# A change to a kernel

A Trainium2 kernel in Tile. Each change is traced through the code before it is run; then its result is given, and at the end why.

## The inputs

From the reference program:

~~~python
D_MODEL = 1024
BATCH = 1
SEQ = 512
DEPTH = 1
CTX_LEN = 256
GRID_W = 64
N_MIXERS = 3
LAYER_TYPES = tuple(i % N_MIXERS for i in range(DEPTH))
N_ATTN = LAYER_TYPES.count(0)
N_S5 = LAYER_TYPES.count(1)
N_HG = LAYER_TYPES.count(2)
DA_HEADS = 8
DA_HEAD_DIM = 64
DA_V_DIM = 2 * DA_HEAD_DIM
Q_BLOCK = 128
ROPE_THETA = 10000.0
S5_GROUP = 16
S5_GROUPS = D_MODEL // S5_GROUP
S5_STATE = 64
HG_HEADS = 8
HG_KEY = D_MODEL // HG_HEADS
HG_VAL = D_MODEL // HG_HEADS
HG_CHUNK = 32
PEER_HEADS = 8
PEER_NKEYS = 128
PEER_EXPERTS = PEER_NKEYS * PEER_NKEYS
PEER_QDIM = 256
PEER_TOPK = 16
PEER_BLOCK = 128
LN_EPS = 1e-5
RMS_EPS = 1e-6
DN_ALPHA = (2 * DEPTH) ** 0.25
DN_BETA = (8 * DEPTH) ** -0.25
kernel_name = "hybrid_diffattn_s5_hgrn2_peer_dit"
F32 = jnp.float32
~~~

The reference program's inputs, by name, type and shape:

~~~text
x: float32 [1, 512, 1024]
c: float32 [1, 1024]
ctx: float32 [1, 256, 1024]
c_ctx: float32 [1024]
ada_w: float32 [1, 1024, 6144]
ada_b: float32 [1, 6144]
ln_g: float32 [1, 2, 1024]
ln_b: float32 [1, 2, 1024]
da_w_in: float32 [1, 1024, 3072]
da_w_out: float32 [1, 1024, 1024]
da_lam_q: float32 [1, 2, 64]
da_lam_k: float32 [1, 2, 64]
da_subln: float32 [1, 128]
s5_lam_re: float32 [0, 2, 64, 64]
s5_lam_im: float32 [0, 2, 64, 64]
s5_log_dt: float32 [0, 2, 64]
s5_b_re: float32 [0, 2, 64, 64, 16]
s5_b_im: float32 [0, 2, 64, 64, 16]
s5_c_re: float32 [0, 2, 64, 16, 64]
s5_c_im: float32 [0, 2, 64, 16, 64]
s5_d: float32 [0, 1024]
s5_w_glu: float32 [0, 1024, 2048]
hg_w_in: float32 [0, 1024, 5120]
hg_w_out: float32 [0, 1024, 1024]
hg_norm: float32 [0, 1024]
hg_lb: float32 [1, 1024]
peer_wq: float32 [1, 1024, 2048]
peer_keys: float32 [1, 2, 128, 128]
peer_u: float32 [1, 16384, 1024]
peer_v: float32 [1, 16384, 1024]
~~~

## The kernel

This version passes the check below. Parts that the changes do not touch are left out, as marked.

~~~python
import math
from contextlib import ExitStack
import numpy as np
import concourse.bass as bass
import concourse.tile as tile
from concourse import mybir
F32 = mybir.dt.float32
FR = mybir.dt.float32r
BF = mybir.dt.bfloat16
HF = mybir.dt.float16
I32 = mybir.dt.int32
U32 = mybir.dt.uint32
AF = mybir.ActivationFunctionType
OP = mybir.AluOpType
AX = mybir.AxisListType
PSUM = bass.MemoryType.PSUM
D = 1024
T = 512
C = 256
S = T + C
KB = D // 128
H = 8
NT = T // 128
E = 16384
TK = 16
DT = 3
TD = DT * 128
SPILL = 48
WITH_CHOICE = {DT: (10, 0), 0: (11, 3), 1: (14, 3), 2: (9, 3)}
WITH_GATES = (2, 2)
HOLD = 3
CH = 16
OB = (2, 1, 2, 2)
GA = 1
GS = 2.0 ** 15
AHEAD = 6
TM = 5
QT = 1
LAST = 0.2
EARLY = 5
EARLY_AT, EARLY_FOR, READY_FOR, LATE_AT = 7.8, 1.4, 0.4, 9.25
GATES_AT = 7.9
SCALE = 8.0
WARM = 28
ADA_FROM = 0.55
ALPHA = 2.0 ** 0.25
LAM_INIT = 0.8 - 0.6 * math.exp(0.0)
def timed(units, start, length=1.0):
    total = max(sum(u[0] for u in units), 1e-9)
    out, done = [], 0.0
    for u in units:
        out.append((start + length * (done + 0.5 * u[0]) / total, u))
        done += u[0]
    return out
def interleave(*streams):
    at = [0] * len(streams)
    late = None
    while True:
        left = [i for i, s in enumerate(streams) if at[i] < len(s)]
        if not left:
            break
        i = min(left, key=lambda i: streams[i][at[i]][0])
        u = streams[i][at[i]][1]
        emit, after = u[1:3]
# ... lines 65 to 76 left out
    def __init__(self, net, engine):
        self.net, self.engine = net, engine
    def __getattr__(self, name):
        def call(*args, **kwargs):
            ins = getattr(self.engine, name)(*args, **kwargs)
            self.net.pin(ins, ins)
            return ins
        return call
class Net:
    def __init__(self, tc, a, out, dump=None, stop=None):
        self.tc, self.nc, self.a, self.out = tc, tc.nc, a, out
        self.dump = dump or {}
        self.stop = stop
    def build(self):
        with ExitStack() as es:
            self.es = es
            tc = self.tc
            self.cp = es.enter_context(tc.tile_pool(name="cp", bufs=1))
# ... lines 95 to 110 left out
    def debug(self, name, ap):
        if name in self.dump:
            self.nc.sync.dma_start(self.dump[name], ap)
    def hi_lo(self, hi, lo, src, lo_engine=None, hi_engine=None):
        nc = self.nc
        (hi_engine or nc.scalar).activation(hi, src, AF.Copy)
        return (lo_engine or nc.vector).tensor_tensor(lo, src, hi.bitcast(F32), op=OP.subtract)
    def mm3(self, out, pairs, first=True, last=True):
        nc = self.nc
        n = len(pairs)
        for i, (lh, ll, rh, rl) in enumerate(pairs):
            ins = nc.tensor.matmul(out, lh, rh, start=first and i == 0, stop=False)
            begun = begun if i else ins
            nc.tensor.matmul(out, lh, rl, start=False, stop=False)
            ins = nc.tensor.matmul(out, ll, rh, start=False, stop=last and i == n - 1)
        return begun, ins
    def rsqrt_newton(self, y, v, tmp, vector=None):
        V = vector or self.nc.vector
        V.scalar_tensor_tensor(tmp, y, -0.5, y, op0=OP.mult, op1=OP.mult)
        V.tensor_tensor(tmp, tmp, v, op=OP.mult)
        V.scalar_tensor_tensor(y, tmp, 1.5, y, op0=OP.add, op1=OP.mult)
    def consts(self):
        nc, a, cp = self.nc, self.a, self.cp
        self.cT = cp.tile([128, KB, 2], F32, name="cT")
        nc.scalar.dma_start(self.cT, a["cT"])
        self.ident = cp.tile([128, 128], F32, name="ident")
        nc.scalar.dma_start(self.ident, a["ident"])
        self.sml = cp.tile([128, 72], F32, name="sml")
# ... lines 139 to 141 left out
        self.ones = cp.tile([128, 1], F32, name="ones")
        nc.vector.memset(self.ones, 1.0)
        self.modc = cp.tile([128, 32], F32, name="modc")
        self.cols = cp.tile([128, 3, KB], F32, name="cols")
        self.idle = cp.tile([128, 256], BF, name="idle")
        self.sub02 = cp.tile([128, 1], F32, name="sub02")
        nc.vector.tensor_scalar(self.sub02, self.subln, 1.0 - LAM_INIT, None, op0=OP.mult)
    def attention(self):
        nc, a, tc = self.nc, self.a, self.tc
        self.dram = self.es.enter_context(tc.tile_pool(name="dram", bufs=1, space=bass.MemoryType.DRAM))
        op = self.onpool = tc.alloc_tile_pool(name="on", bufs=1, side="right")
        one = lambda x: op.tile([128, T], x, name="osc", bufs=H + 1)
# ... lines 154 to 156 left out
        self.s0 = op.tile([128, NT, H], F32, name="s0")
        wp = self.wpool = tc.alloc_tile_pool(name="wp", bufs=1, side="right", reuse_waits="tile")
        up = tc.alloc_tile_pool(name="up", bufs=1, side="right")
        uh = up.tile([128, KB, S], FR, name="uh")
        ul = up.tile([128, KB, S], FR, name="ul")
        cosT = up.tile([128, T], F32, name="cosT")
        sinT = up.tile([128, T], F32, name="sinT")
        es = ExitStack()
        WU, RAW, BANKS = {}, {}, {}
        def load(key):
            for k in range(len(RAW), min(key + 1, 24 + H)):
                RAW[k] = (self.wh.tile([128, KB, 128], F32, name="w7") if k == 23 + H else
                          wp.tile([128, KB, 128], F32, name="wraw", bufs=2))
                src = a["w_qkv"][k] if k < 24 else a["w_out"][(k - 24) * 128:(k - 23) * 128, :]
                self.loaded = (nc.sync if k < 3 else nc.scalar).dma_start(RAW[k].rearrange("p a b -> p (a b)"), src)
        def split(key):
            for k in range(len(WU), min(key + 1, 24)):
                load(k)
                hi = wp.tile([128, KB, 128], FR, name="whi", bufs=3)
                lo = wp.tile([128, KB, 128], FR, name="wlo", bufs=3)
                self.hi_lo(hi, lo, RAW[k])
                WU[k] = (hi, lo)
        self.pw = tc.alloc_tile_pool(name="pw", bufs=1, space=PSUM, reuse_waits="tile")
        qkv_bank = self.long_bank = lambda: self.pw.tile([128, 512], F32, name="qkv", bufs=3)
        FIRST = [(0, T, C), (0, 0, T), (1, 0, T)]
        with tc.tile_pool(name="st", bufs=1) as st, tc.tile_pool(name="stp", bufs=1, space=PSUM) as sp:
            SY = Pinned(self, nc.sync)
            idle = self.idle
            nc.vector.memset(idle, 0.0)
            rest = sp.tile([128, 512], F32, name="rest")
            keep = lambda n: self.keep(rest, n)
            keep(WARM)
            sT = st.tile([128, KB, 2], F32, name="sT")
            nc.scalar.activation(sT, self.cT, AF.Silu)
            sc = st.tile([128, KB, 4], FR, name="sc")
            self.hi_lo(sc[:, :, :2], sc[:, :, 2:], sT)
            xT = st.tile([128, KB, T], F32, name="xT")
            cxT = st.tile([128, KB, C], F32, name="cxT")
            md = st.tile([128, 2, KB, 2], F32, name="md")
            base = st.tile([128, 2, KB], F32, name="base")
            nc.vector.tensor_copy(base[:, 0], self.adab[:, :KB])
            nc.vector.tensor_scalar(base[:, 1], self.adab[:, KB:2 * KB], 1.0, None, op0=OP.add)
            V, A, PE = self.V, self.A, self.T
            AW, MP, HL = {}, {}, {}
            def columns(g):
                AW[g] = st.tile([128, KB, 2, 128], F32, name="aw", bufs=4)
                SY.dma_start(AW[g].rearrange("p a b c -> p (a b c)"), a["ada_a"][g])
            def tokens(g):
                SY.dma_start(xT[:, g], a["xT"][:, g])
                SY.dma_start(cxT[:, g], a["cxT"][:, g])
            def weights(key):
                load(key)
                self.pin(self.loaded, self.loaded)
            def parted(key):
                hi = wp.tile([128, KB, 128], FR, name="whi", bufs=3)
                lo = wp.tile([128, KB, 128], FR, name="wlo", bufs=3)
                self.hi_lo(hi, lo, RAW[key], V, A)
                WU[key] = (hi, lo)
            def split_columns(g, i):
                ah = st.tile([128, 4, 256], FR, name="ah", bufs=4)
                al = st.tile([128, 4, 256], FR, name="al", bufs=4)
                self.hi_lo(ah, al, AW[g][:, 4 * i:4 * i + 4].rearrange("p a b c -> p a (b c)"), V, A)
                HL[g, i] = ah, al
            def gains(g, i):
                if i == 0:
                    MP[g] = sp.tile([128, 512], F32, name="mp", bufs=2)
                ah, al = HL[g, i]
                for k in range(4):
                    kb = 4 * i + k
                    for r in (ah, al):
                        PE.matmul(MP[g][:4, :256], sc[:, kb], r[:, k], start=kb == 0 and r is ah,
                                  stop=kb == KB - 1 and r is al)
            def modulate(g):
                ms = st.tile([4, 256], F32, name="ms", bufs=2)
                mt = sp.tile([128, 2, 4], F32, name="mt", bufs=2)
                A.activation(ms, MP[g][:4, :256], AF.Copy)
                for f in range(2):
                    PE.transpose(mt[:, f], ms[:, f * 128:(f + 1) * 128], self.ident[:4, :4])
                at = md[:, :, g]
                V.tensor_tensor(at, mt[:, :, 0:2], base[:, :, g, None].to_broadcast([128, 2, 2]), op=OP.add)
                V.tensor_tensor(at, at, mt[:, :, 2:4], op=OP.add)
            def inputs(g):
                for c, src, ts in ((0, xT, slice(0, T)), (1, cxT, slice(T, S))):
                    uf, bias, scale = src[:, g], md[:, 0, g, c:c + 1], md[:, 1, g, c:c + 1]
                    A.activation(uh[:, g, ts], uf, AF.Identity, bias=bias, scale=scale)
                    if c:
                        A.activation(uf, uf, AF.Identity, bias=bias, scale=scale)
                    else:
                        V.tensor_scalar(uf, uf, scale, bias, op0=OP.mult, op1=OP.add)
                    V.tensor_tensor(ul[:, g, ts], uf, uh[:, g, ts].bitcast(F32), op=OP.subtract)
            def sums(g, *which):
                for i in which:
                    key, lo, m = FIRST[i]
                    if g == 0:
                        BANKS[i] = qkv_bank()
                    hi_, lo_ = WU[key]
                    self.pin(*self.mm3(BANKS[i][:, :m], [(hi_[:, g], lo_[:, g], uh[:, g, lo:lo + m], ul[:, g, lo:lo + m])],
                                       first=g == 0, last=g == KB - 1))
# ... lines 255 to 297 left out
        ap = es.enter_context(tc.tile_pool(name="ap", bufs=1, reuse_waits="tile"))
        pq = es.enter_context(tc.tile_pool(name="pq", bufs=1, space=PSUM, reuse_waits="tile"))
        sbc = ap.tile([128, D], F32, name="sbc")
        nc.sync.dma_start(sbc, a["c_row"].to_broadcast([128, D]))
        lamt = ap.tile([128, 4, 64], F32, name="sq")
        nc.sync.dma_start(lamt, a["lam"].rearrange("(o a) d -> o a d", o=1).to_broadcast([128, 4, 64]))
        def weigh_second():
            nc.scalar.activation(sbc, sbc, AF.Silu)
            ls = ap.tile([128, 4], F32, name="ls")
            for c in range(2):
                nc.vector.scalar_tensor_tensor(lamt[:, c], lamt[:, c], 1.0, lamt[:, 2 + c], op0=OP.mult, op1=OP.mult,
                                               accum_out=ls[:, c:c + 1])
            nc.scalar.activation(ls[:, 2:4], ls[:, 0:2], AF.Exp)
            nc.vector.tensor_sub(ls[:, 0:1], ls[:, 3:4], ls[:, 2:3])
            nc.vector.tensor_scalar(self.nlam, ls[:, 0:1], -LAM_INIT, None, op0=OP.add)
        self.nlam = self.cp.tile([128, 1], F32, name="nlam")
        KS, QS, VT = {}, {}, {}
        def proj_units(R, name, key, lo, n, parts, pre, after):
            def part(i):
                def go():
                    if i == 0:
                        if pre:
                            pre()
                        split(key)
                        R[name] = qkv_bank()
                    if i == parts - 1:
                        load(key + 3)
# ... lines 325 to 335 left out
        def rope(ps, kf):
            sw = ap.tile([128, T], F32, name="sw")
            for r in range(4):
                nc.scalar.activation(sw[32 * r:32 * r + 32], ps[32 * (r ^ 1):32 * (r ^ 1) + 32], AF.Copy)
            nc.vector.tensor_tensor(kf, ps, cosT, op=OP.mult)
            nc.vector.tensor_tensor(sw, sw, sinT, op=OP.mult)
            return sw
        def qkv_units(h):
# ... lines 344 to 348 left out
            R = {}
            def k_lat_post():
                kf = R["kf"] = ap.tile([128, T], F32, name="kf")
                R["sw"] = rope(R["k"], kf)
            def k_lat_post2():
                kh = R["kh"] = R.get("kh") or ap.tile([128, 2, S], FR, name="kh")
                kf = R["kf"]
                nc.vector.tensor_tensor(kf, kf, R["sw"], op=OP.add)
                self.hi_lo(kh[:, 0, :T], kh[:, 1, :T], kf)
            def k_ctx_part():
                kh = R["kh"] = R.get("kh") or ap.tile([128, 2, S], FR, name="kh")
                self.hi_lo(kh[:, 0, T:], kh[:, 1, T:], R["c"][:, :C])
            def k_ctx_post():
                k_ctx_part()
                k_send()
            def k_send():
                kh = R["kh"]
                for c in range(2):
                    ks = KS[h, c] = ap.tile([128, S], FR, name="ks", bufs=4)
                    for g in range(2):
                        nc.sync.dma_start(ks[64 * g:64 * g + 64].bitcast(F32), kh[64 * c:64 * c + 64, g].bitcast(F32))
            def q_post():
                qf = R["qf"] = ap.tile([128, T], F32, name="kf")
                R["sw"] = rope(R["q"], qf)
            def q_post2():
                qh = ap.tile([128, 2, S], FR, name="kh")
                qf = R["qf"]
                nc.vector.tensor_tensor(qf, qf, R["sw"], op=OP.add)
                nc.scalar.activation(qh[:, 0, :T], qf, AF.Copy, scale=0.125)
                nc.vector.scalar_tensor_tensor(qh[:, 1, :T], qf, 0.125, qh[:, 0, :T].bitcast(F32),
                                               op0=OP.mult, op1=OP.subtract)
                for c in range(2):
                    qs = QS[h, c] = ap.tile([128, 2, T], FR, name="qs", bufs=4)
                    for g in range(2):
                        self.stacked = nc.sync.dma_start(qs[64 * g:64 * g + 64].bitcast(F32),
                                                         qh[64 * c:64 * c + 64, :, :T].bitcast(F32))
            def v_tok(t):
                def go():
                    split(kv[1])
                    if t == 0:
                        for d in range(2):
                            VT[2 * p + d] = ap.tile([128, 2, 6, 128], FR, name="vt", bufs=3)
                    if t % 3 != 1:
                        R["v"] = qkv_bank().rearrange("p (a b) -> p a b", a=2)
                    ps = R["v", t] = R["v"]
                    if t == 5:
                        load(kv[1] + 3)
                    wv = lambda w, kb: w.rearrange("p a b -> p (a b)")[:, (kb % 4) * 256:(kb % 4 + 1) * 256]
                    ts = slice(t * 128, (t + 1) * 128)
                    self.mm3(ps[:, t % 3 % 2], [(uh[:, kb, ts], ul[:, kb, ts], wv(WU[kv[kb // 4]][0], kb), wv(WU[kv[kb // 4]][1], kb))
# ... lines 399 to 402 left out
            def v_post(t, n):
                def go():
                    ps = R["v", t]
                    for d in range(2):
                        vt = VT[2 * p + d]
                        self.hi_lo(vt[:, 0, t:t + n], vt[:, 1, t:t + n], ps[:, :n, d * 128:(d + 1) * 128])
                return go
            def vu(t):
                return [(2600, v_tok(t), None), (2600, v_tok(t + 1), v_post(t, 2)), (2600, v_tok(t + 2), v_post(t + 2, 1))]
            def with_post(units, i, post):
                cost, emit, after = units[i]
                units[i] = (cost, emit, lambda: (after and after(), post()))
                return units
            def k_units():
                return (proj_units(R, "k", kk, 0, T, 4, None, k_lat_post)
                        + with_post(proj_units(R, "c", kk, T, C, 2, None, k_ctx_post), 0, k_lat_post2))
            def q_units():
                return proj_units(R, "q", kq, 0, T, 4, None, q_post)
# ... lines 421 to 425 left out
            if odd:
                U = q_units() + with_post(k_units(), 0, q_post2)
                return U + vu(0) + vu(3) if p == 3 else vu(3) + U
            U = k_units() + q_units()
            return U + [(10, None, q_post2)] if p == 3 else U + with_post(vu(0), 0, q_post2)
        def attn_units(h):
            ST = {}
            def score(t):
                def go():
                    ps = ST["s", t] = pq.tile([128, 2, S], F32, name="sc")
                    cut = ((0, 512, S), (0, 256, S))
                    for c in range(2):
                        for n0, n1 in zip(cut[c], cut[c][1:]):
                            for v in range(2):
                                nc.tensor.matmul(ps[:, c, n0:n1], QS[h, c][:, v, t * 128:(t + 1) * 128], KS[h, c][:, n0:n1],
                                                 start=v == 0, stop=v == 1)
                return go
            def score_post(t):
                def go():
                    m = ST["m", t] = ap.tile([128, 12], F32, name="m", bufs=4)
                    self.mark = nc.vector.tensor_reduce(m[:, 0:2], ST["s", t], axis=AX.X, op=OP.max, negate=True)
                    for c in range(2):
                        e = ST["e", t, c] = ap.tile([128, S], F32, name=f"e{c}", bufs=2 - c)
                        acc = self.s0[:, t, h:h + 1] if c == 0 else m[:, 3:4]
                        nc.scalar.activation(e, ST["s", t][:, c], AF.Exp, bias=m[:, c:c + 1], scale=1.0, accum_out=acc)
                return go
            def combine(t):
                def go():
                    m, e0, e1 = ST["m", t], ST["e", t, 0], ST["e", t, 1]
                    nc.vector.reciprocal(m[:, 5:6], m[:, 3:4])
                    nc.vector.scalar_tensor_tensor(m[:, 6:7], m[:, 5:6], self.nlam, self.s0[:, t, h:h + 1],
                                                   op0=OP.mult, op1=OP.mult)
                    nc.vector.scalar_tensor_tensor(e0, e1, m[:, 6:7], e0, op0=OP.mult, op1=OP.add)
                return go
            def trans(t, half):
                def go():
                    ps = ST["t", t, half] = pq.tile([128, 3, 128], F32, name="ta", bufs=2)
                    for j in range(3):
                        kb = 3 * half + j
                        nc.tensor.transpose(ps[:, j], ST["e", t, 0][:, kb * 128:(kb + 1) * 128], self.ident)
                return go
            def trans_post(t, half):
                def go():
                    if t % 2 == 0 and half == 0:
                        ST["a", t // 2] = ap.tile([128, 2, 6, 256], FR, name="at", bufs=2)
                    at = ST["a", t // 2]
                    s0 = (t % 2) * 128
                    self.hi_lo(at[:, 0, 3 * half:3 * half + 3, s0:s0 + 128], at[:, 1, 3 * half:3 * half + 3, s0:s0 + 128],
                               ST["t", t, half])
                return go
            def av(q, i):
                def go():
                    if i == 0:
                        ST["o", q] = pq.tile([128, 256], F32, name="ta", bufs=2)
                    at, vt = ST["a", q], VT[h]
                    self.mm3(ST["o", q],
                             [(vt[:, 0, k], vt[:, 1, k], at[:, 0, k], at[:, 1, k]) for k in range(3 * i, 3 * i + 3)],
                             first=i == 0, last=i == 1)
                return go
            def av_post(q):
                def go():
                    qs = slice(256 * q, 256 * q + 256)
                    nc.scalar.activation(self.osc[h][:, qs], ST["o", q], AF.Copy, scale=self.sub02)
                    if q == 0:
                        ST["sq"] = ap.tile([128, T], F32, name="sq")
                    nc.scalar.activation(ST["sq"][:, qs], ST["o", q], AF.Square)
                return go
            def rms():
                ST["ss"] = pq.tile([128, 512], F32, name="ta", bufs=2)
                for t in range(NT):
                    nc.tensor.matmul(ST["ss"][:, t:t + 1], ST["sq"][:, t * 128:(t + 1) * 128], self.ones, start=True, stop=True)
            def rms_post():
                v = ap.tile([128, 3, NT], F32, name="v", bufs=2)
                s0 = self.s0[:, :, h]
                nc.vector.scalar_tensor_tensor(v[:, 0], s0, 1e-6, s0, op0=OP.mult, op1=OP.mult)
                nc.vector.scalar_tensor_tensor(v[:, 0], ST["ss"][:, :NT], 1.0 / 128, v[:, 0], op0=OP.mult, op1=OP.add)
                vi = v.bitcast(I32)
                nc.vector.tensor_scalar(vi[:, 2], vi[:, 0], 1, None, op0=OP.logical_shift_right)
                nc.vector.tensor_scalar(vi[:, 1], vi[:, 2], -1.0, float(0x5f375a00), op0=OP.mult, op1=OP.add)
                for _ in range(3):
                    self.rsqrt_newton(v[:, 1], v[:, 0], v[:, 2])
                ST["r"] = v[:, 1]
            def scale():
                ST["b"] = pq.tile([128, 512], F32, name="ta", bufs=2)
                for t in range(NT):
                    nc.tensor.transpose(ST["b"][:, t * 128:(t + 1) * 128], ST["r"][:, t:t + 1].to_broadcast([128, 128]), self.ident)
            def scale_post():
                nc.vector.tensor_tensor(self.osc[h], self.osc[h], ST["b"], op=OP.mult)
                (waiting.append if self.wh is None else convert)(h)
# ... lines 515 to 520 left out
            out += [(5.2, rms, rms_post), (SCALE if h < H - 1 else 5.5, scale, scale_post)]
            return [(h + 1 + lag - (LAST if h == 7 else 0) + 0.25 * x, (0, e, p, 1)) for x, e, p in sorted(out, key=lambda u: u[0])]
        def ada_units(n0, n1):
            def one(n):
                def go():
                    for k in (n, n + 1):
                        if k < n1 and k not in AW:
                            AW[k] = ap.tile([128, D], F32, name="adw", bufs=2)
                            nc.scalar.dma_start(AW[k], a["ada_b2"][k])
                    ins = nc.vector.scalar_tensor_tensor(AW[n], AW[n], 1.0, sbc, op0=OP.mult, op1=OP.mult,
                                                         accum_out=self.modc[:, n:n + 1])
                    if self.mark:
                        self.behind(ins, self.mark)
                return (1000, None, go)
            return [one(n) for n in range(n0, n1)]
        AW, self.WH, Z = {}, {}, {}
        self.mark = None
        self.wh, waiting = None, []
        def convert(h):
            self.oh[h] = self.wh.tile([128, T], FR, name="oh", bufs=H)
            self.ol[h] = one(FR)
            self.hi_lo(self.oh[h], self.ol[h], self.osc[h])
        def gate():
            nc.vector.tensor_tensor(self.modc, self.modc, self.adab[:, 16:48], op=OP.add)
            self.row(sbc, self.modc, 0, qkv_bank)
            cols = self.cols
            nc.vector.tensor_scalar(cols[:, 2], self.modc[:, 16:24], 1.0, None, op0=OP.add)
            nc.vector.tensor_tensor(cols[:, 0], self.sml[:, 49:57], cols[:, 2], op=OP.mult)
            nc.vector.tensor_tensor(cols[:, 1], self.sml[:, 57:65], cols[:, 2], op=OP.mult)
            nc.vector.tensor_tensor(cols[:, 1], cols[:, 1], self.modc[:, 8:16], op=OP.add)
        def weigh(h):
            load(24 + h)
            w = RAW[24 + h].rearrange("p a b -> p (a b)")
            nc.vector.tensor_tensor(w, w, sbc, op=OP.mult)
        def split_out(h, pool):
            load(24 + h)
            names, bufs = (("whi", "wlo"), 3) if pool is wp else (("wh", "wl"), EARLY - 3)
            hi, lo = [pool.tile([128, KB, 128], FR, name=x, bufs=bufs) for x in names]
            self.hi_lo(hi, lo, RAW[24 + h])
            self.WH[h] = [x.rearrange("p a b -> p (a b)") for x in (hi, lo)]
            load(min(24 + h + 2, 22 + H))
        def end():
            up.release()
            self.wh = tc.alloc_tile_pool(name="wh", bufs=1, side="right", reuse_waits="tile")
            self.z = []
            for t in range(NT):
                self.z.append(self.wh.tile([128, D], F32, name="z", bufs=NT))
                nc.sync.dma_start(self.z[t], a["x"][t * 128:(t + 1) * 128])
        def early(b, h0, h1):
            def go():
                t, n = divmod(b, 2)
                if h0 == 0:
                    Z[b] = qkv_bank()
                self.project(Z[b], t, n, h0, h1, last=EARLY)
            def post():
                t, n = divmod(b, 2)
                z = self.z[t][:, 512 * n:512 * n + 512]
                o = ap.tile([128, 512], F32, name="kf")
                nc.vector.tensor_tensor(o, Z[b], sbc[:, 512 * n:512 * n + 512], op=OP.mult)
                nc.vector.scalar_tensor_tensor(z, z, ALPHA, o, op0=OP.mult, op1=OP.add)
            return (h1 - h0, go, post if h1 == EARLY else None)
        def late(b):
            def go():
                self.begin(*divmod(b, 2))
            return (H - 1 - EARLY, go, None)
        self.PO = {}
        lag = 0.12
        A, B, G = [], [], []
        for h in range(H):
            if h < 6:
                A += timed(qkv_units(h), h)
            B += attn_units(h)
        G += timed(ada_units(0, 32), ADA_FROM, GATES_AT - ADA_FROM)
        G.append((GATES_AT, (0, gate, None)))
        A += timed(qkv_units(6) + qkv_units(7), 6, 1.5)
        A.append((7.5, (0, None, end)))
        first = []
        for h in range(EARLY):
            first += [lambda h=h: split_out(h, wp if h < 3 else self.wh), lambda h=h: h in waiting and convert(h)]
        A += timed([(1, None, f) for f in first], 7.5, READY_FOR)
        P = []
        for b in range(0, 2 * NT, 3):
            g = range(b, min(b + 3, 2 * NT))
            P += [early(i, 0, 3) for i in g] + [early(i, 3, EARLY) for i in g]
        A += timed(P, EARLY_AT, EARLY_FOR)
        for h in range(EARLY, H):
            G.append((8.2 + 0.2 * (h - EARLY), (0, None, lambda h=h: weigh(h))))
            A.append((EARLY_AT + EARLY_FOR, (0, None, lambda h=h: split_out(h, wp))))
        A += [(LATE_AT, late(b)) for b in range(3)]
        B.sort(key=lambda u: u[0])
        interleave(A, B, G)
        es.close()
        self.debug("s0", self.s0)
        self.debug("modc", self.modc)
    def project(self, out, t, n, h0, h1, first=0, last=H):
        ts, ns = slice(t * 128, (t + 1) * 128), slice(n * 512, n * 512 + 512)
        self.mm3(out, [(self.oh[h][:, ts], self.ol[h][:, ts], self.WH[h][0][:, ns], self.WH[h][1][:, ns])
                       for h in range(h0, h1)], first=h0 == first, last=h1 == last)
    def begin(self, t, n):
        self.PO[t, n] = self.long_bank()
        self.project(self.PO[t, n], t, n, EARLY, H - 1, first=EARLY)
    def row(self, dst, cols, f0, bank, act=None, pe=None):
        act, pe = act or self.nc.scalar, pe or self.nc.tensor
        for f in range(KB):
            if f % 4 == 0:
                t = bank()
            pe.transpose(t[:, (f % 4) * 128:(f % 4 + 1) * 128], cols[:, f0 + f:f0 + f + 1].to_broadcast([128, 128]),
                                self.ident)
            if f % 4 == 3:
                act.activation(dst[:, (f - 3) * 128:(f + 1) * 128], t, AF.Copy)
    def norm_stats(self, pool, src, tag):
        nc = self.nc
        st = pool.tile([128, 2, 6], F32, name=tag + "st", bufs=2)
        for i in range(2):
            nc.vector.bn_stats(st[:, i], src[:, 512 * i:512 * i + 512])
        m = pool.tile([128, 8], F32, name=tag + "m", bufs=2)
# ... lines 637 to 643 left out
    def mix(self):
        nc, a, tc = self.nc, self.a, self.tc
        es = ExitStack()
        self.u2p = tc.alloc_tile_pool(name="u2p", bufs=1, reuse_waits="tile")
        self.u2h = self.u2p.tile([128, KB, T], FR, name="u2h")
        self.u2l = self.u2p.tile([128, KB, T], FR, name="u2l")
        mx = es.enter_context(tc.tile_pool(name="mx", bufs=1, reuse_waits="tile"))
        ps = es.enter_context(tc.tile_pool(name="mps", bufs=1, space=PSUM, reuse_waits="tile"))
        self.nd = self.dram.tile([NT, 128, D], F32, name="nd")
        self.hd = self.dram.tile([NT, 128, D], F32, name="hd")
        self.keys = self.u2p.tile([128, 2, 128], F32, name="keys")
        nc.sync.dma_start(self.keys, a["keysT"])
        self.Q, self.WQ, W, PQ = {}, {}, {}, {}
        for k in range(4):
            raw = self.WQ[k] = self.wh.tile([128, KB, 128], F32, name=("wh", "wl")[k // 2], bufs=2)
            nc.sync.dma_start(raw.rearrange("p a b -> p (a b)"), a["w_q"][k])
        def product(k, t0, t1):
            if t0 == 0:
                PQ[k] = ps.tile([128, 512], F32, name="b", bufs=2)
            (hi, lo), hs = W[k], slice(128 * t0, 128 * t1)
            self.pin(*self.mm3(PQ[k][:, hs], [(hi[:, kb], lo[:, kb], self.u2h[:, kb, hs], self.u2l[:, kb, hs]) for kb in range(KB)]))
        cols, V, A, PE = self.cols, self.V, self.A, self.T
        M, X, U = {}, {}, {}
        def total(t):
            z = self.z[t]
            for n in range(2):
                if (t, n) not in self.PO:
                    self.begin(t, n)
                self.project(self.PO[t, n], t, n, H - 1, H, first=EARLY)
            st = mx.tile([128, 2, 6], F32, name="st", bufs=4)
            m = M[t] = mx.tile([128, 8], F32, name="m", bufs=4)
# ... lines 675 to 682 left out
        def normed(t):
            m = M[t]
            V.reciprocal(m[:, 4:5], m[:, 3:4])
            self.rsqrt_newton(m[:, 4:5], m[:, 2:3], m[:, 5:6], V)
            V.scalar_tensor_tensor(m[:, 6:7], m[:, 0:1], -1.0, m[:, 4:5], op0=OP.mult, op1=OP.mult)
            x = X[t] = mx.tile([128, D], F32, name="x", bufs=3)
            A.activation(x, self.z[t], AF.Identity, bias=m[:, 6:7], scale=m[:, 4:5])
            nc.sync.dma_start(self.nd[t], x)
        def turned(t):
            pool, name = (self.wpool, "wraw") if t == NT - 1 else (mx, "u")
            u = U[t] = pool.tile([128, KB, 128], F32, name=name, bufs=2)
            for n in range(2):
                tp = ps.tile([128, 4, 128], F32, name="tp", bufs=2)
# ... lines 696 to 704 left out
        def parts(t):
            ts = slice(t * 128, (t + 1) * 128)
            for ks in (slice(0, 4), slice(4, 8)):
                self.hi_lo(self.u2h[:, ks, ts], self.u2l[:, ks, ts], U[t][:, ks], V, A)
        def block(k):
            W[k] = [mx.tile([128, KB, 128], FR, name=x, bufs=2) for x in ("qh", "ql")]
            self.hi_lo(*W[k], self.WQ[k], V, A)
# ... lines 712 to 721 left out
        rest = ps.tile([128, 512], F32, name="rest")
# ... lines 723 to 735 left out
        for k in range(2):
            product(k, 2, NT)
            self.Q[k] = self.wpool.tile([128, T], F32, name="wraw", bufs=2) if k else self.wh.tile([128, T], F32, name="w7")
# ... lines 739 to 743 left out
    def peer(self):
        nc, a, tc = self.nc, self.a, self.tc
        es = ExitStack()
        rp = es.enter_context(tc.tile_pool(name="rp", bufs=1, reuse_waits="tile"))
        self.pp = es.enter_context(tc.tile_pool(name="pp", bufs=1, space=PSUM, reuse_waits="tile"))
        self.pv = tc.alloc_tile_pool(name="pv", bufs=1, space=PSUM, reuse_waits="tile")
        self.u2t = rp.tile([128, D], F32, name="u2t")
        self.row2 = self.pv.tile([128, D], F32, name="row2")
        self.gg = rp.tile([128, NT, H * TK], F32, name="gg")
        self.eidx = rp.tile([128, H * TK], I32, name="eidx")
        self.act = rp.tile([128, H * TK], F32, name="act")
        self.facc = rp.tile([128, D], F32, name="facc")
        self.g2 = rp.tile([128, D], F32, name="g2")
        self.UR, self.AT = {}, {}
        self.GR, self.held, self.prepared = {}, [], None
        self.fetched = 0
        self.ad = self.dram.tile([64, 128, 2 * TD], F32, name="ad")
        self.gd = self.dram.tile([16, 128, TD // 32, 8, 32], F32, name="gd")
        self.ro = tc.alloc_tile_pool(name="ro", bufs=1, reuse_waits="tile")
        self.i1f = self.ro.tile([128, NT, H * TK], F32, name="i1f")
        self.i2f = self.ro.tile([128, NT, H * TK], F32, name="i2f")
        self.pes = es
        self.early = [j for j in range(128) if self.spilled(j)]
        self.done, self.ready = 0, []
        self.O = {}
        self.scores()
        self.choose(DT)
        self.choose(0)
        self.row(self.g2, self.modc, 24, self.bank, self.A, self.T)
        with tc.tile_pool(name="gt", bufs=1, reuse_waits="tile") as gt:
            self.gt = gt
            self.choose(1, lambda: self.turn(0))
            self.split_gates(0)
            self.onehot(0, 0)
# ... lines 778 to 791 left out
        self.debug("gg", self.gg)
        self.ahead(len(self.early) - self.done, 0, self.V)
        self.pv.release()
        self.row2 = self.u2t
# ... lines 796 to 798 left out
    def behind(self, ins, before):
        self.tc.add_manual_dep(ins.ins, before.ins.name,
                               mybir.DependencyInfo(mybir.DependencyClass.NoSync, mybir.DependencyReason.DATA),
                               reason="pace")
    def keep(self, bank, n):
        for _ in range(n):
            self.T.matmul(bank[:, :256], self.idle[:, :128], self.idle, start=True, stop=True)
    def pin(self, begun, ins):
        e = begun.ins.engine
        if e in self.pinned:
            self.behind(begun, self.pinned[e])
        self.pinned[e] = ins
    def ahead(self, n, rows=0, lo_engine=None):
        for i in range(min(n, len(self.early) - self.done)):
            self.split_ahead(self.done + 3, lo_engine)
            self.up(self.early[self.done], self.ready[self.done], self.A)
            self.done += 1
            new = rows * (i + 1) // n - rows * i // n
            if new:
                self.some(self.fetched + new, HOLD)
    def split_ahead(self, n, lo_engine=None):
        while len(self.ready) < min(n, len(self.early)):
            self.ready.append(self.split_up(self.early[len(self.ready)], self.A, lo_engine))
    def bank(self):
        return self.pv.tile([128, 512], F32, name="v", bufs=4)
    def scores(self):
        nc, a, tc, ro = self.nc, self.a, self.tc, self.ro
        self.val = ro.tile([128, NT, 2 * H, TK], F32, name="val")
        self.idx = ro.tile([128, NT, 2 * H, TK], U32, name="idx")
        with tc.tile_pool(name="qp", bufs=1, reuse_waits="tile") as qp:
            keys, RAW = self.keys, self.WQ
            def load(k):
                if k < 16:
                    RAW[k] = qp.tile([128, KB, 128], F32, name="qraw", bufs=2)
                    nc.sync.dma_start(RAW[k].rearrange("p a b -> p (a b)"), a["w_q"][k])
            for k in range(4, 6):
                load(k)
            kst = ro.tile([128, 2, TK], F32, name="kst")
            nc.sync.dma_start(kst, a["kst"])
            self.iota = ro.tile([128, 128, 2], HF, name="iota")
            nc.sync.dma_start(self.iota.rearrange("p i t -> p (i t)"), a["iota"])
            self.kst = ro.tile([128, 2, TK], BF, name="kb16")
            nc.vector.tensor_copy(self.kst, kst)
            Q, S = self.Q, {}
            def split(k):
                if k < 2 * H:
                    S[k] = [qp.tile([128, KB, 128], FR, name=x, bufs=2) for x in ("qhi", "qlo")]
                    self.A.activation(S[k][0], RAW[k], AF.Copy)
                    (nc.vector if k < 4 else self.P).tensor_tensor(S[k][1], RAW[k], S[k][0].bitcast(F32), op=OP.subtract)
                    load(k + 2 if k > 3 else 16)
            def product(k):
                hi, lo = S[k]
                pq = self.bank()
                self.pin(*self.mm3(pq, [(hi[:, kb], lo[:, kb], self.u2h[:, kb], self.u2l[:, kb]) for kb in range(KB)]))
                Q[k] = qp.tile([128, T], F32, name="q", bufs=2)
                self.A.activation(Q[k], pq, AF.Copy)
            split(2)
            split(3)
            for k in range(2 * H):
# ... lines 858 to 869 left out
                s = qp.tile([128, NT, 128], F32, name="s", bufs=2)
# ... lines 871 to 873 left out
                if k == 1:
# ... lines 875 to 881 left out
                    self.ag = self.pes.enter_context(tc.tile_pool(name="ag", bufs=1, side="right", reuse_waits="tile"))
                    self.ug = tc.alloc_tile_pool(name="ug", bufs=1, side="right", reuse_waits="tile")
                    row, skip = self.rows(0), []
                if 3 <= k < 13:
                    t, step = divmod(k - 5, 2)
                    if k in (3, 5, 7, 9):
                        skip.append(self.ag.tile([128, D], F32, name="gr", bufs=5))
                        nc.sync.dma_start(skip[-1], self.nd[len(skip) - 1])
                    if k > 4:
                        self.P.tensor_tensor(skip[t], skip[t], row[step], op=(OP.mult, OP.add)[step])
                        if step:
                            self.P.dma_start(self.hd[t], skip[t])
    def choose(self, t, then=None):
        tiles, rows = WITH_CHOICE[t]
# ... lines 896 to 907 left out
    def decide(self, t, h0, h1):
        nc, ro = self.nc, self.ro
        N = h1 - h0
        V = self.V
        val, idx = self.val[:, t, 2 * h0:2 * h1], self.idx[:, t, 2 * h0:2 * h1]
        cand = ro.tile([128, N, 112], F32, name="cand")
# ... lines 914 to 919 left out
        pos = ro.tile([128, N, TK], U32, name="pos")
        top = ro.tile([128, N, TK], F32, name="top")
# ... lines 922 to 925 left out
        yield 1
        by_head = lambda x: x[:, t].rearrange("p (h k) -> p h k", k=TK)[:, h0:h1]
        g = by_head(self.gg)
        V.tensor_tensor(g, top, top[:, :, 0:1].to_broadcast([128, N, TK]), op=OP.subtract)
        yield 1
        posb = ro.tile([128, N, TK], BF, name="posb")
        V.tensor_copy(posb, pos)
        dif = ro.tile([128, 2 * N, TK], BF, name="dif")
# ... lines 934 to 936 left out
        m = ro.tile(full, BF, name="m1", bufs=1)
# ... lines 938 to 942 left out
        pi = ro.tile([128, 2, N, TK], U32, name="pi")
        V.tensor_scalar(pi[:, 0], pos, 15, None, op0=OP.bitwise_and)
        V.tensor_scalar(pi[:, 1], pos, 3, None, op0=OP.bitwise_and)
        pb = ro.tile([128, 2, N, TK], BF, name="pb")
        V.tensor_copy(pb, pi)
        bb = ro.tile([128, N, TK], BF, name="bb")
# ... lines 949 to 951 left out
        m = ro.tile(full, BF, name="m1", bufs=1)
# ... lines 953 to 958 left out
        sm = ro.tile([128, N], F32, name="sm")
# ... lines 960 to 962 left out
    def top16(self, val, idx, s):
        V = self.V
        for r in range(2):
            k = slice(8 * r, 8 * r + 8)
            V.max(val[:, k], s)
            V.max_index(idx[:, k], val[:, k], s)
            if r == 0:
                V.match_replace(s, val[:, k], s, -3e38)
    def spilled(self, j):
        p = j // 2
        return p == 0 or (p + 1) * SPILL // 64 > p * SPILL // 64
    def split_up(self, j, act=None, lo_engine=None):
        p, i, ug = j // 2, j % 2, self.ug
        raw = ug.tile([128, KB, 128], F32, name="ur", bufs=4)
        self.nc.sync.dma_start(raw.rearrange("p a b -> p (a b)"), self.a["u_t"][p, :, D * i:D * i + D])
        hi = ug.tile([128, KB, 128], FR, name="uhi", bufs=3)
        lo = ug.tile([128, KB, 128], FR, name="ulo", bufs=3)
        (act or self.nc.scalar).activation(hi, raw, AF.Copy)
        self.paced = (lo_engine or self.nc.gpsimd).tensor_tensor(lo, raw, hi.bitcast(F32), op=OP.subtract)
        return hi, lo
    def up(self, j, split=None, act=None):
        p, i, ug = j // 2, j % 2, self.ug
        if i == 0:
            self.AT[p] = (ug if self.spilled(j) else self.gp).tile([128, 2, TD], F32, name="at", bufs=2)
        hi, lo = split or self.split_up(j)
        pa = self.pp.tile([128, 512], F32, name="a", bufs=2)
        run = self.mm3(pa[:, :TD], [(hi[:, kb], lo[:, kb], self.u2h[:, kb, :TD], self.u2l[:, kb, :TD]) for kb in range(KB)])
        if act:
            self.pin(*run)
        (act or self.nc.scalar).activation(self.AT[p][:, i], pa[:, :TD], AF.Gelu_apprx_tanh)
        if self.spilled(j) and i == 1:
            self.nc.sync.dma_start(self.ad[p], self.AT[p].rearrange("p j t -> p (j t)"))
    def turn(self, t):
        gt, p = self.gt, self.bank()
        for n, src in enumerate((self.i1f, self.i2f, self.gg)):
            self.T.transpose(p[:, n * 128:(n + 1) * 128], src[:, t], self.ident)
        self.ii = gt.tile([128, 2, 128], HF, name="ii", bufs=2)
        self.gf = gt.tile([128, 128], F32, name="gf", bufs=2)
        self.A.activation(self.ii.rearrange("p a b -> p (a b)"), p[:, :256], AF.Copy)
        self.A.activation(self.gf, p[:, 256:384], AF.Copy, scale=GS)
    def split_gates(self, t):
        gt = self.gt
        gh = gt.tile([128, 128], HF, name="gh", bufs=2)
        gl = gt.tile([128, 128], HF, name="gl", bufs=2)
        self.V.tensor_copy(gh, self.gf)
        self.V.tensor_tensor(gl, self.gf, gh, op=OP.subtract)
        self.choice = self.ii, gh, gl
    def onehot(self, t, n):
        full = [128, CH // 2, 128, 2]
        ii, gh, gl = self.choice
        io = self.iota[:, None].to_broadcast(full)
        wide = lambda x: x[:, CH * n:CH * n + CH].rearrange("p (a t) -> p a t", t=2)[:, :, None, :].to_broadcast(full)
        o1, o2, oh, ol = [self.gt.tile(full, HF, name=x, bufs=y) for x, y in zip(("o1", "o2", "oh", "ol"), OB)]
        self.V.tensor_tensor(o2, io, wide(ii[:, 1]), op=OP.is_equal)
        self.V.tensor_tensor(oh, o2, wide(gh), op=OP.mult)
        self.V.tensor_tensor(ol, o2, wide(gl), op=OP.mult)
        self.V.tensor_tensor(o1, io, wide(ii[:, 0]), op=OP.is_equal)
        self.O[t, n] = o1, oh, ol
    def gates(self, t, n):
        nc = self.nc
        o1, oh, ol = self.O[t, n]
        if n % (32 // CH) == 0:
            self.W = self.gt.tile([128, 128, 32], F32, name="w", bufs=2)
        w = self.W
        for q in range(CH // 4):
            p = self.bank()
            for i in range(4):
                at = lambda x: x[:, 2 * q + i // 2, :, i % 2]
                ps = p[:, i * 128:(i + 1) * 128]
                self.T.matmul(ps, at(o1), at(oh), start=True, stop=False)
# ... lines 1033 to 1040 left out
    def fetch(self, n):
        nc, a, K = self.nc, self.a, H * TK
        k = n % K
        self.GR[n] = self.ag.tile([128, D], F32, name="gr", bufs=5)
        ins = nc.gpsimd.indirect_dma_start(out=self.GR[n], out_offset=None, in_=a["peer_v"] if n >= K else a["peer_u"],
                                           in_offset=bass.IndirectOffsetOnAxis(ap=self.eidx[:, k:k + 1], axis=0))
        self.behind(ins, self.paced)
# ... lines 1048 to 1063 left out
    def some(self, end, hold=0):
        new = list(range(self.fetched, end))
        for n in new:
            self.fetch(n)
        self.fetched = end
        if hold:
            self.held += new
            use, self.held = self.held[:-hold], self.held[-hold:]
        else:
            use, self.held = self.held, new
        for n in use:
            self.gather(n)
    def down(self):
        nc, a, tc = self.nc, self.a, self.tc
        vp = tc.alloc_tile_pool(name="vp", bufs=1, reuse_waits="tile")
        self.gp = vp
        ap = tc.alloc_tile_pool(name="acc", bufs=1, space=PSUM, reuse_waits="tile")
        acc = [[ap.tile([128, 512], F32, name="v", bufs=6) for _ in range(2)] for _ in range(DT)]
        gq, vq, ready = {}, {}, {}
        def prepare(j, at_end=None, vector=nc.vector, act=nc.scalar):
            if j % 2 == 0:
                vq[j // 2] = vp.tile([128, 2, D], F32, name="vr", bufs=2)
                nc.scalar.dma_start(vq[j // 2].rearrange("p j d -> p (j d)"), a["v_t"][j // 2])
                if self.spilled(j):
                    self.AT[j // 2] = vp.tile([128, 2, TD], F32, name="ar", bufs=2)
                    nc.sync.dma_start(self.AT[j // 2].rearrange("p j t -> p (j t)"), self.ad[j // 2])
            if j % 8 == 0:
                gq[j // 8] = vp.tile([128, TD // 32, 8, 32], F32, name="gq", bufs=2)
# ... lines 1092 to 1094 left out
            vh = pool.tile([128, D], FR, name="vh", bufs=bufs)
            vl = pool.tile([128, D], FR, name="vl", bufs=bufs)
            self.hi_lo(vh, vl, vq[j // 2][:, j % 2], vector, act)
            w = vp.tile([128, TD], F32, name="w", bufs=2)
            wh = pool.tile([128, TD], FR, name="wh", bufs=bufs)
            wl = pool.tile([128, TD], FR, name="wl", bufs=bufs)
# ... lines 1101 to 1110 left out
        n0 = self.fetched
        at = lambda i: min(n0 + (256 - n0) * max(i, 0) // 116, 256)
        row, skip = [], {}
        def accumulate(j, t, halves=(0, 1)):
            wh, wl, vh, vl = ready[j]
            ts = slice(128 * t, 128 * t + 128)
            for n in halves:
                ns = slice(512 * n, 512 * n + 512)
                self.mm3(acc[t][n], [(wh[:, ts], wl[:, ts], vh[:, ns], vl[:, ns])], first=j == 0, last=j == 127)
        for j in range(128 - TM):
            if at(j - 1) == 256 and not row:
                row += self.rows(1)
                skip[DT] = self.residual(self.ag.tile([128, D], F32, name="gr", bufs=5), DT)
                self.finish(self.ag, row, skip, DT, [self.facc[:, :512], self.facc[:, 512:]])
            prepare(j + 2)
            for t in range(DT):
# ... lines 1127 to 1134 left out
        fp = tc.alloc_tile_pool(name="fp", bufs=1, side="right", reuse_waits="tile")
        for j in range(130 - TM, 128):
            prepare(j, fp if j > 130 - TM else None)
        for t in range(DT):
            skip[t] = self.residual(fp.tile([128, D], F32, name="h", bufs=3), t)
        for t in range(DT):
            for n in range(2):
                for j in range(128 - TM, 128):
                    accumulate(j, t, (n,))
            self.finish(fp, row, skip, t, acc[t])
        fp.release()
        vp.release()
        ap.release()
    def rows(self, i):
        row = []
        for n in (2 * i, 2 * i + 1):
            row.append(self.ag.tile([128, D], F32, name="gr", bufs=5))
            self.nc.sync.dma_start(row[-1], self.a["ln"][n:n + 1].to_broadcast([128, D]))
        return row
    def residual(self, h, t):
        self.nc.sync.dma_start(h, self.hd[t])
        return h
    def finish(self, fp, row, skip, t, f):
        nc = self.nc
        y = skip[t]
        for i in range(2):
            ns = slice(512 * i, 512 * i + 512)
            gf = fp.tile([128, 512], F32, name="gf", bufs=2)
# ... lines 1163 to 1165 left out
        for i in range(2):
            ns = slice(512 * i, 512 * i + 512)
            if i == 1 and t != DT - 1:
                nc.scalar.activation(y[:, ns], y[:, ns], AF.Identity, bias=bias, scale=scale)
                nc.gpsimd.tensor_tensor(y[:, ns], y[:, ns], row[0][:, ns], op=OP.mult)
                nc.gpsimd.tensor_tensor(y[:, ns], y[:, ns], row[1][:, ns], op=OP.add)
            else:
                nc.vector.scalar_tensor_tensor(y[:, ns], y[:, ns], mean, row[0][:, ns], op0=OP.subtract, op1=OP.mult)
                nc.vector.scalar_tensor_tensor(y[:, ns], y[:, ns], rstd, row[1][:, ns], op0=OP.mult, op1=OP.add)
            nc.sync.dma_start(self.out[0, t * 128:(t + 1) * 128, ns], y[:, ns])
_OUT = ((1, 512, 1024), "float32")
def layout(x, c, ctx, c_ctx, ada_w, ada_b, ln_g, ln_b, da_w_in, da_w_out, da_lam_q, da_lam_k, da_subln,
           peer_wq, peer_keys, peer_u, peer_v, **unused):
    f = lambda v: np.ascontiguousarray(v)
    r = {}
    x, ctx = x[0], ctx[0]
# ... lines 1182 to 1200 left out
    r["iota"] = np.tile(np.repeat(np.arange(128, dtype=np.float16), 2), (128, 1))
    k = np.arange(TK)
    r["kst"] = np.tile(np.stack([np.where(k < 4, 16 * k, 48 + 4 * k), k]).astype(np.float32), (128, 1, 1))
# ... lines 1204 to 1206 left out
    inv = (np.float32(10000.0) ** (-np.arange(16, dtype=np.float32) / np.float32(16))).astype(np.float32)
    row = np.repeat(np.arange(T // 64, dtype=np.float32), 64)
    col = np.tile(np.arange(64, dtype=np.float32), T // 64)
    ang = np.concatenate([row[:, None] * inv, col[:, None] * inv], axis=-1)
    cos, sin = np.cos(ang).T, np.sin(ang).T
    r["cosT"] = f(np.tile(cos, (4, 1)).astype(np.float32))
# ... lines 1213 to 1222 left out
def program(nc, arrays, dump=None, stop=None):
    a = {n: nc.dram_tensor(f"in_{n}_dram", v.shape, mybir.dt.from_np(v.dtype), kind="ExternalInput").ap()
         for n, v in arrays.items()}
    out = nc.dram_tensor("out_0_dram", _OUT[0], F32, kind="ExternalOutput").ap()
    with tile.TileContext(nc) as tc:
        Net(tc, a, out, dump, stop).build()
def kernel(**inputs):
    import concourse.bacc as bacc
    from concourse.bass_utils import run_bass_kernel_spmd
    nc = bacc.Bacc("TRN2", target_bir_lowering=False, num_devices=1)
    arrays = layout(**{n: np.asarray(v) for n, v in inputs.items()})
    program(nc, arrays)
    r = run_bass_kernel_spmd(nc, [{f"in_{n}_dram": v for n, v in arrays.items()}], core_ids=[0])
    return r.results[0]["out_0_dram"]
~~~

## The check

Each version is built for the chip and then run in the instruction-level simulator with its race detector on. The run must end, and the outputs must be finite and agree with the reference within bounds. A version can fail by a data race, a semaphore race, a deadlock, NaN or inf, wrong values, a read of memory that it has not written, or a refusal by the build. The simulator fills memory that was never written with NaN and refuses most reads of bytes that still belong to an earlier tile. Tile gives a tile its slot at its first write; tiles of one tag take their slots in the order in which the code first writes them, while other ready work may be reordered; a deadlock over slots is found when the kernel is built.

## Change 1, to the kernel above

~~~diff
--- before.py
+++ after.py
@@ -38,7 +38,7 @@
 QT = 1
 LAST = 0.2
 EARLY = 5
-EARLY_AT, EARLY_FOR, READY_FOR, LATE_AT = 7.8, 1.4, 0.4, 9.25
+EARLY_AT, EARLY_FOR, READY_FOR, LATE_AT = 7.62, 1.58, 0.4, 9.25
 GATES_AT = 7.9
 SCALE = 8.0
 WARM = 28
@@ -601,7 +601,7 @@
         P = []
         for b in range(0, 2 * NT, 3):
             g = range(b, min(b + 3, 2 * NT))
-            P += [early(i, 0, 3) for i in g] + [early(i, 3, EARLY) for i in g]
+            P += [early(i, h, h + 1) for h in range(EARLY) for i in g]
         A += timed(P, EARLY_AT, EARLY_FOR)
         for h in range(EARLY, H):
             G.append((8.2 + 0.2 * (h - EARLY), (0, None, lambda h=h: weigh(h))))
~~~

### Trace

1. The hunks.
   - Hunk 1: `EARLY_AT, EARLY_FOR` go from 7.8, 1.4 to 7.62, 1.58. This moves the emission times of the `P` units in stream `A`. Their sum stays 9.2, so `split_out(h, wp)` for heads 5 to 7 keeps its time.
   - Hunk 2: each output block `b` is accumulated one head at a time, and blocks alternate within a group of three. It touches PSUM tag "qkv" (`bufs=3`), `Z[b]`, `sbc`, tag "kf" and the start/stop flags of `mm3`.

2. Accumulation flags. `early(i, h, h + 1)` calls `self.project(Z[b], t, n, h0, h1, last=EARLY)`. `first=h0 == first` is true only at h=0, and `last=h1 == last` only at h1=5. Each block therefore has one start at head 0 and one stop at head 4.
   - Does interleaving the groups clear another group's bits? Each `Z[b]` is a [128, 512] float32 tile, 2 KiB per partition, which is one whole bank. The Trainium skill's PSUM page bounds a start's clearing to the bank it writes, so three open groups in three banks do not disturb each other.
   - `if h0 == 0: Z[b] = qkv_bank()` and `post if h1 == EARLY` each fire once per block. The flags are sound.

3. Operands. Can a `P` unit be emitted before `self.oh[h]` or `self.WH[h]` exists, now that its time (from 7.62) lies inside the span of `first` (7.5 to 7.9)? `interleave` takes each stream in list order through `at[i]`, and `A` is not sorted. The ten `first` units precede `P` in the list, at 7.52, 7.56, ..., 7.88. The unit of `convert(4)` at 7.88 thus stands before the first `P` unit in the list, and that `P` unit needs only head 0.
   - Heads 0 to 4 reach `waiting`: head 4's scale unit is at 5.12 + 0.25·8 = 7.12, before `end` at 7.5. This closes.

4. New times of `P`. Eight blocks times five heads give 40 units of cost 1, so unit k is at 7.62 + 0.0395·(k + 0.5).
   - k=0: 7.640 (block 0, head 0). k=1: 7.679 (block 1). k=2: 7.719 (block 2). k=6: 7.877. k=7: 7.916.
   - k=12: 8.114, block 0 with h1=5, the first unit with a `post`.
   - A middle trip, k=15, opens block 3 at 8.232; the last, k=39, is at 9.180.
   - Since `A` is held to list order, units 0 to 6 follow the unit of `convert(4)` at 7.88 with times below 7.9.

5. What does stream `G` do at that point? The `ada_units` end at about 0.55 + 7.35·31.5/32 = 7.785, then `G.append((GATES_AT, (0, gate, None)))` stands at 7.9. With the `A` heads 7.88, 7.640, ..., 7.877 all smaller, `interleave` emits units 0 to 6 before `gate`. Unit 7 at 7.916 follows it.

6. Banks at `gate`. It calls `self.row(sbc, self.modc, 0, qkv_bank)`, which takes `t = bank()` at f=0 and f=4: two more "qkv" tiles. Tag "qkv" has three slots.
   - By then units 0, 1 and 2 have written `Z[0]`, `Z[1]`, `Z[2]`, all still open.
   - Earlier qkv tiles end with the projections before 7.5, and `late(b)` comes at 9.25. So `gate`'s first tile needs the slot of one of the three `Z` tiles.

7. When is a `Z` slot released? After its last reader, in `post`: `nc.vector.tensor_tensor(o, Z[b], sbc[:, 512 * n:512 * n + 512], op=OP.mult)`. The earliest `post` belongs to k=12 at 8.114, emitted after `gate`. It reads `sbc`, which `row` writes by `act.activation(dst[...], t, AF.Copy)` from the bank being waited for.
   - The cycle: transposes of `gate` wait for a slot of `Z[0..2]`; that slot waits for a `post`; the `post` waits for `sbc`; `sbc` waits for the transposes.
   - Block 0 uses columns 0 to 511, filled from `gate`'s first tile, and that tile already lacks a slot.

8. Could reordering free it? Letting `gate`'s tile go before a `Z` would break it, but tiles of one tag are first written in code order, so `Z[0]`, `Z[1]`, `Z[2]` come first. Advancing `post` is barred by its true dependency on `sbc`.
   - The former timing as a comparison: block 0 at 7.8525, block 1 at 7.9575, `gate` at 7.9 between them. One `Z` was open, two slots were free for `gate`, and blocks 1 and 2 followed once its copies were done. This agrees with the earlier version running.

9. Left-out lines: part of `interleave` is unseen, after `emit, after = u[1:3]`. The choice of stream is printed, and a delayed `after` only puts `post` later, so the cycle does not rest on the missing part. The size of `pw` is explicit.

10. Forecast. The only fault found is the slot cycle on "qkv", which holds on every schedule allowed and appears when slots are assigned during the build. Flags, operands and emission order of the weights are sound. The version is expected to end in a deadlock.

Verdict before the run: it deadlocks (chance of passing: 3 in 100).

### Result

The version deadlocked.

~~~text
DeadlockException: Deadlock detected!
Tile wh_4181 (needed by I-4182, InstDMACopy from kernel.py::659) is waiting for a slot of tag 'wh' (without tag= or offset=, a tile's tag is its name) of pool 'wh' (bufs=2); all of that tag's slots are held by wh_3614, wh_3650.
Tile wl_4185 (needed by I-4186, InstDMACopy from kernel.py::659) is waiting for a slot of tag 'wl' (without tag= or offset=, a tile's tag is its name) of pool 'wh' (bufs=2); all of that tag's slots are held by wl_3615, wl_3651.
Tile qkv_3704 (needed by I-3705, InstMatmult from kernel.py::627) is waiting for a slot of tag 'qkv' (without tag= or offset=, a tile's tag is its name) of pool 'pw' (bufs=3); all of that tag's slots are held by qkv_3671, qkv_3679, qkv_3683.
If the tiles on a line above must be live at the same time, raise bufs= for their tag or give some of them another tag.
  line 1234, in kernel: program(nc, arrays)
  line 1227, in program: with tile.TileContext(nc) as tc:
~~~

## Trying a fix

Step 7 found this cycle, on step 6's count: `qkv_3671`, `qkv_3679` and `qkv_3683` are the three open `Z` banks, and `qkv_3704` is a later tile, likely `gate`'s first. The held `wh` and `wl` slots follow from it. `gate` must precede those banks.

~~~diff
--- before.py
+++ after.py
@@ -40,5 +40,5 @@
 EARLY = 5
 EARLY_AT, EARLY_FOR, READY_FOR, LATE_AT = 7.62, 1.58, 0.4, 9.25
-GATES_AT = 7.9
+GATES_AT = 7.85
 SCALE = 8.0
 WARM = 28
~~~

With `gate` at 7.85 it precedes the `A` unit at 7.88, which stands before every `P` unit in list order, so both of its banks come before `Z[0]` and every `post` can read `sbc`. The last `ada_units` entry moves to about 7.74, still with units of `A` between it and `gate`. No space is added. Left-out scheduling in `interleave` and a later slot fault remain the risks, both small. Chance of passing: 88 in 100.

The patched version passed the check.

The run confirms that moving `gate` ahead of the `Z` banks ends the deadlock; the patched version was not run on a chip. The patch cures the fault and keeps both hunks, but `ada_units` get a shorter span. "`gate` must precede those banks" is too strict: after `Z[0]` and `Z[1]` the third slot would do, freed by the copy for the second tile. Placing `gate` in `A` before `P` is another possible place, untested.

## Why change 1 failed

A tile that waits for a slot must not be needed by the reader that frees that slot. Here `gate` supplies `sbc` and takes two "qkv" tiles, so as long as it takes them from that tag it has to be emitted while at least one of the three "qkv" slots can be freed without a `post`. The rule comes from the code (`bufs=3`) and the message. Counted from the marks of the left-out lines, the message's line 627 is the `pe.transpose` in `row`, and of the printed calls of `row` only `gate`'s takes "qkv" tiles, so `qkv_3704` is `gate`'s. Before the change the timing protected these lines: `gate` at 7.9 fell between blocks 0 and 1, with two slots free.

On a chip. The build stops while the instructions are being ordered, so no program exists and nothing reaches a chip.

The trace in hindsight. Steps 6 and 7 hold, and they decided it. The recount agrees: 40 units of 0.0395, unit 6 at 7.877, unit 12 at 8.114, block 3 opening at 8.232, the last at 9.180, and the former 7.8525 and 7.9575.

The result settles the doubt of step 8, whether reordering frees a slot: it does not. Step 9 reasoned around the unprinted part of `interleave`, and the message bears it out. The trace did not mention the "wh" and "wl" waits, which went away in the patched version together with the "qkv" wait. It named no second fault, and the run of the patched version showed none.

To carry over. When accumulations are interleaved or moved earlier so that more banks of a tag are open at once, list every other taker of that tag emitted before the first release, and check whether the releasing reader needs that taker's result.
